# A change to a kernel

A Trainium2 kernel in raw Bass. Each change is traced through the code before it is run; then its result is given, and at the end why.

## The inputs

From the reference program:

~~~python
D_MODEL = 1024
BATCH = 1
SEQ = 256
DEPTH = 2
ATTN_HEADS = 8
HEAD_DIM = 64
ATTN_WIDTH = ATTN_HEADS * HEAD_DIM
CONV_GROUPS = 8
CONV_WIDTH = D_MODEL - ATTN_WIDTH
CONV_KERNEL = 31
MIX_IN = 3 * ATTN_WIDTH + 2 * CONV_WIDTH
ROPE_THETA = 10000.0
MOBA_BLOCK = 256
MOBA_TOPK = 3
MOBA_Q_CHUNK = 32
PEER_HEADS = 8
PEER_NKEYS = 128
PEER_EXPERTS = PEER_NKEYS * PEER_NKEYS
PEER_QDIM = 256
PEER_HALF = PEER_QDIM // 2
PEER_TOPK = 16
PEER_TOK_CHUNK = 128
DEEPNORM_ALPHA = (2 * DEPTH) ** 0.25
DEEPNORM_BETA = (8 * DEPTH) ** -0.25
LN_EPS = 1e-5
kernel_name = "hymba_moba_conformer_peer_deepnorm"
_drawn_inputs = setup_inputs
def setup_inputs(seed: int = 0) -> dict:
    key = jax.random.key(seed)
    ks = jax.random.split(key, 16)
    f32 = jnp.float32
    x = jax.random.normal(ks[0], (BATCH, SEQ, D_MODEL), f32)
    col_scale = jnp.concatenate([
        jnp.ones((2 * ATTN_WIDTH,), f32),
        jnp.full((ATTN_WIDTH,), DEEPNORM_BETA, f32),
        jnp.ones((2 * CONV_WIDTH,), f32)])
    w_in = jax.random.normal(ks[1], (DEPTH, D_MODEL, MIX_IN), f32) * D_MODEL ** -0.5 * col_scale
    conv_w = jax.random.normal(ks[2], (DEPTH, CONV_KERNEL, CONV_WIDTH), f32) * CONV_KERNEL ** -0.5
    conv_b = 0.01 * jax.random.normal(ks[3], (DEPTH, CONV_WIDTH), f32)
    conv_ln_g = 1.0 + 0.01 * jax.random.normal(ks[4], (DEPTH, CONV_WIDTH), f32)
    conv_ln_b = 0.01 * jax.random.normal(ks[5], (DEPTH, CONV_WIDTH), f32)
    w_out = jax.random.normal(ks[6], (DEPTH, D_MODEL, D_MODEL), f32) * D_MODEL ** -0.5 * DEEPNORM_BETA
    ln1_g = 1.0 + 0.01 * jax.random.normal(ks[7], (DEPTH, D_MODEL), f32)
    ln1_b = 0.01 * jax.random.normal(ks[8], (DEPTH, D_MODEL), f32)
    peer_wq = jax.random.normal(ks[9], (DEPTH, D_MODEL, PEER_HEADS * PEER_QDIM), f32) * D_MODEL ** -0.5
    peer_keys = jax.random.normal(ks[10], (DEPTH, PEER_HEADS, 2, PEER_NKEYS, PEER_HALF), f32) * PEER_HALF ** -0.5
    peer_u = jax.random.normal(ks[11], (DEPTH, PEER_EXPERTS, D_MODEL), f32) * D_MODEL ** -0.5
    peer_v = jax.random.normal(ks[12], (DEPTH, PEER_EXPERTS, D_MODEL), f32) * DEEPNORM_BETA
    ln2_g = 1.0 + 0.01 * jax.random.normal(ks[13], (DEPTH, D_MODEL), f32)
    ln2_b = 0.01 * jax.random.normal(ks[14], (DEPTH, D_MODEL), f32)
    return {"x": x, "w_in": w_in, "conv_w": conv_w, "conv_b": conv_b,
            "conv_ln_g": conv_ln_g, "conv_ln_b": conv_ln_b, "w_out": w_out,
            "ln1_g": ln1_g, "ln1_b": ln1_b, "peer_wq": peer_wq, "peer_keys": peer_keys,
            "peer_u": peer_u, "peer_v": peer_v, "ln2_g": ln2_g, "ln2_b": ln2_b}
def setup_inputs(seed=0):
    import zlib
    import numpy as np
    out = dict(_drawn_inputs(seed))
    spreads = {}
    factors = {'conv_b': 2.841, 'conv_ln_g': 3.419, 'conv_ln_b': 3.476}
    for name, (base, spread) in spreads.items():
        noise = np.random.default_rng([zlib.crc32(name.encode()), seed]).standard_normal(out[name].shape)
        drawn = base * np.exp(spread * noise) if base else spread * noise
        out[name] = __import__('jax').numpy.asarray(drawn.astype(out[name].dtype))
    for name, factor in factors.items():
        out[name] = (out[name] * factor).astype(out[name].dtype)
    return out
~~~

## The kernel

This version passes the check below. Parts that the changes do not touch are left out, as marked.

~~~python
from contextlib import ExitStack
import numpy as np
import concourse.bass as bass
from concourse import mybir
P = 128
SEQ, D, DEPTH = 256, 1024, 2
HEADS, DH = 8, 64
AW = HEADS * DH
CW = D - AW
TAPS = 31
PH, NK, TOPK = 8, 128, 16
HC = 2 * PH
# ... lines 13 to 17 left out
TT = SEQ // P
KC = D // P
CT = CW // P
PAIRS = HEADS // 2
HALF = D // 2
AG0 = 0
QKV0 = AG0 + 2 * CT
WO0 = QKV0 + 3 * (KC // 2)
# ... lines 26 to 30 left out
HI_LEAD, LO_LEAD = 3, 2
WHI_LEAD, WLO_LEAD = 2, 1
GROUP = 8
# ... lines 34 to 43 stand in the diff
TOP_GROUPS = 4
AT_START, AT_NORM = (20, 4), (0, 44)
KEEP_X = 5
# ... lines 47 to 54 left out
PARTS = 3
SEG = NK // 2
WIDE, NARROW = 4, 4
# ... lines 58 to 64 stand in the diff
        self.per_layer, self.unit, self.primed = per_layer, unit, primed
        self.one = (self.sem, unit)
    def __call__(self, layer, k):
        return self.sem, (layer * self.per_layer + k + self.primed) * self.unit
class Steps:
    def __init__(self, engine, sem, base, per_turn):
        self.engine, self.sem, self.per_turn = engine, sem, per_turn
# ... lines 72 to 76 left out
    def settle(self, n=None):
        self.engine.wait_ge(self.sem, self.base + (self.n if n is None else n))
    def settle_alone(self, held):
        self.settle()
# ... lines 81 to 83 left out
    def ended(self, turn, turns=1):
        assert turn.n == turn.per_turn, (turn.n, turn.per_turn)
        self.n += turns * turn.n
def build(nc, x_in, stream, keys_t, conv_p, ln_p, rope, causal, x1_dram, out):
# ... lines 88 to 91 left out
    ds = bass.ds
    ctx = ExitStack()
    with ctx:
        start = (nc.sbuf_base + 31) // 32 * 32
        used = [start]
        def place(name, shape, dt=f32, at=None):
            size = int(np.prod(shape[1:])) * (2 if dt == bf16 else 4)
# ... lines 99 to 101 left out
            return nc.alloc_sbuf_tensor_at(name, shape, dt, offset=at)
# ... lines 103 to 112 left out
        ident = place("ident", [P, P])
# ... lines 114 to 124 left out
        assert used[0] <= nc.sbuf_top, used[0]
        h_blocks = h[:, :].rearrange("p (b t) -> p b t", t=SEQ)
        def inside(name, at, shape, dt=f32):
            assert at + int(np.prod(shape[1:])) * 4 <= NK * SEQ * 4
            return place(name, shape, dt, at=act + at)
        ln2_g, ln2_b = inside("ln2_g", 0, [P, D]), inside("ln2_b", 4096, [P, D])
# ... lines 131 to 137 stand in the diff
        sg = inside("sigmoid", 36864, [P, CT, SEQ])
        rstd = inside("conv_rstd", 40960, [P, 2, SEQ])
        q_sb = inside("q_rotated", 43008, [P, TT, AW])
        k_sb = inside("k_rotated", 47104, [P, TT, AW])
        m1, m2 = inside("rope_cos_part", 51200, [P, AW]), inside("rope_sin_part", 53248, [P, AW])
# ... lines 143 to 153 stand in the diff
        qp_t = inside("peer_q_t", 19968, [P, HC, SEQ])
        keys_sb = inside("keys_sb", 67584, [P, HC, NK])
        s_at = (NK * 3 // 4) * SEQ * 4
# ... lines 157 to 177 left out
        def piece(n):
            cut[0] += n
            assert cut[0] <= 160
# ... lines 181 to 184 left out
        bank = [ctx.enter_context(nc.psum_tensor(f"bank{n}", [P, 512], f32)) for n in range(8)]
        acc_banks = bank[0:4]
        ring_banks = bank[4:8]
        ag_banks = [bank[2 * c:2 * c + 2] for c in range(CT)]
        conv_banks = {2: bank[7], 3: bank[6]}
        mean_bank, var_bank, pt_bank, pv_bank = bank[0], bank[1], bank[4], bank[5]
        score_banks = bank[6:8]
        def signal(name, per_layer, unit=1, primed=0):
            return Signal(ctx, nc, name, per_layer, unit, primed)
# ... lines 194 to 205 left out
        conv_in = signal("conv_params_in", 1, 16)
# ... lines 207 to 209 left out
        sig_done, conv_u = signal("sigmoid_done", CT), signal("conv_u", CT)
        rotated, v_done = signal("rotated", 2 * TT), signal("v_done", TT)
        qk_ps, qk_done = signal("qk_t_ps", 4), signal("qk_t_done", 4)
        sc_ps = signal("scores_ps", HEADS)
        masks_made, eps_made = signal("masks_made", 2), signal("eps_made", 1)
        max_done, exp_done = signal("max_done", HEADS), signal("exp_done", 2 * HEADS)
        pr_done, pt_ps = signal("probs_done", HEADS), signal("probs_t_ps", HEADS)
        pt_done, pv_ps = signal("probs_t_done", HEADS), signal("pv_ps", PAIRS)
        mix_hi, mix_lo = signal("mixed_hi", PAIRS), signal("mixed_lo", PAIRS)
        mix_conv_hi, mix_conv = signal("mixed_conv_hi", CT), signal("mixed_conv", CT)
# ... lines 220 to 222 left out
        std_done, normed = signal("conv_std_done", 1), signal("conv_normed", CT)
        silu_done = signal("silu_done", CT)
        ln_meaned, ln_squared = signal("ln_mean", 2 * TT), signal("ln_squares", 2 * TT)
# ... lines 226 to 232 stand in the diff
        best_done, gate_exp = signal("best_done", 1), signal("gate_exp", 1)
        chosen, chosen_ps = signal("chosen", 1), signal("chosen_t_ps", TT)
# ... lines 235 to 250 left out
        def _(sp):
            def load(turn, rows, j):
                sp.wait_ge(*lo_done[j](0, turn))
                sp.dma_start(raw[:, j, :], stream[ds((RING * rows + j) * P, P), :])\
# ... lines 255 to 262 left out
            for layer in range(DEPTH):
                first = layer * turns
                with sp.Fori(first + 1, first + attn) as turn:
                    for j in range(RING):
                        load(turn, turn, j)
                for turn, rows in ((attn, conv), (conv, attn)):
                    for j in range(RING):
                        load(first + turn, first + rows, j)
                with sp.Fori(first + conv + 1, first + turns + (layer + 1 < DEPTH)) as turn:
                    for j in range(RING):
                        load(turn, turn, j)
            for t in range(TT):
                for c in range(2):
                    cols = slice(c * HALF, (c + 1) * HALF)
# ... lines 277 to 281 left out
        def _(pool):
# ... lines 283 to 286 left out
            nc.gpsimd.memset(ident[:, :], 0.0).then_inc(*pool_setup.one)
            pool.wait_ge(*pool_setup(0, 1))
            nc.gpsimd.affine_select(out=tri_f[:, :], in_=tri_f[:, :], compare_op=ALU.is_ge,
                                    fill=MASKED, base=0, pattern=[[-1, P]], channel_multiplier=1)
            nc.gpsimd.affine_select(out=ident[:, :], in_=ident[:, :], compare_op=ALU.not_equal,
# ... lines 292 to 297 stand in the diff
                        ws[:, j, 1, :], h[:, ds(i * (RING * SEQ) + j * SEQ, SEQ)],
                        ws[:, j, 0, :].bitcast(f32), ALU.subtract).then_inc(*wlo_done.one)
# ... lines 300 to 303 left out
        def _(act):
# ... lines 305 to 307 left out
            for layer in range(DEPTH):
                def head(turn, j):
# ... lines 310 to 312 left out
                    nc.scalar.activation(hi[:, j, :], raw[:, j, :], ACT.Copy).then_inc(*hi_done.one)
                def x_heads(done):
                    for c in range(4):
                        act.wait_ge(*xt_ps(layer, done + c + 1))
                        nc.scalar.activation(
                            xt[:, 2 * c:2 * c + 2, 0, :],
                            ring_banks[c][:, :].rearrange("p (k t) -> p k t", k=2), ACT.Copy)\
                          .then_inc(*xt_hi.one)
                def root(which, t):
# ... lines 322 to 327 left out
                    nc.scalar.activation(ln_std[:, t:t + 1], ln_squares[:, t:t + 1], ACT.Sqrt,
                                         scale=1.0 / D, bias=eps[:, :]).then_inc(*ln_root.one)
                if layer == 0:
                    act.wait_ge(*eps_made(0, 1))
                if layer == 0:
                    head(0, AG0)
                x_heads(0)
                for n in range(AG0 + (2 if layer else 1), AG0 + HI_LEAD):
                    head(0, n)
                act.dma_start(conv_sb[:, :, :], conv_p[ds(layer * P, P), :])\
                   .then_inc(*conv_in.one)
                def qk_transposed(c):
                    act.wait_ge(*qk_ps(layer, c + 1))
                    nc.scalar.activation((q_t, k_t)[c // 2][:, 2 * (c % 2):2 * (c % 2) + 2, :],
# ... lines 342 to 349 stand in the diff
                    if (n - AG0) % 2:
# ... lines 351 to 362 stand in the diff
                act.dma_start(ln1_b[:, :], ln_p[ds(layer * 4 + 1, 1), :].to_broadcast([P, D]))\
                   .then_inc(*params_in.one)
                def conv_from_ps(c):
                    act.wait_ge(*conv_ps(layer, c - 1))
                    nc.scalar.activation(acc[:, c, :], conv_banks[c][:, 0:SEQ], ACT.Identity,
                                         scale=1.0, bias=conv_sb[:, c, TAPS:TAPS + 1])\
# ... lines 369 to 375 stand in the diff
                        qk_transposed(1)
                conv_from_ps(3)
                head(0, WO0 - 1)
                def probs_transposed(g):
                    act.wait_ge(*pt_ps(layer, g + 1))
                    nc.scalar.activation(p_t[:, g % PROBS_RING, :], pt_bank[:, 0:3 * P], ACT.Copy)\
                      .then_inc(*pt_done.one)
                def pv_heads(pair):
                    act.wait_ge(*pv_ps(layer, pair + 1))
                    nc.scalar.activation(mixed[:, pair, 0, :], pv_bank[:, 0:SEQ], ACT.Copy)\
                      .then_inc(*mix_hi.one)
                def exps(g):
                    act.wait_ge(*max_done(layer, g + 1))
                    slot = g % PROBS_RING
                    for t, (c0, c1) in enumerate(((0, P), (P, 3 * P))):
                        nc.scalar.activation(pr[:, slot, c0:c1], score_banks[g % 2][:, c0:c1],
                                             ACT.Exp, scale=SCALE,
# ... lines 393 to 406 left out
                for c in range(CT):
                    act.wait_ge(*normed(layer, c + 1))
                    nc.scalar.activation(sq[:, c, :], xc[:, c, :], ACT.Silu,
                                         bias=conv_sb[:, c, TAPS + 2:TAPS + 3],
                                         scale=conv_sb[:, c, TAPS + 1:TAPS + 2])\
                      .then_inc(*silu_done.one)
                    act.wait_ge(*silu_done(layer, c + 1))
                    nc.scalar.activation(mixed[:, PAIRS + c, 0, :], sq[:, c, :], ACT.Copy)\
# ... lines 415 to 418 left out
                for t in range(TT):
                    nc.scalar.activation(v_sb[:, t, :], bank[4 + t][:, :], ACT.Copy)\
# ... lines 421 to 423 left out
                for g in range(HEADS):
                    probs_transposed(g)
                    if g + 2 < HEADS:
# ... lines 427 to 432 left out
                act.dma_start(keys_sb[:, :, :], keys_t[ds(layer * P, P), :]).then_inc(*keys_in.one)
# ... lines 434 to 442 left out
                def score_group(c):
                    for t in range(TT):
                        act.wait_ge(*sp_ps(layer, TT * c + t + 1))
                        at = (t * HC + c * TOP_GROUPS) * NK
                        nc.scalar.activation(s_sb[:, at:at + TOP_GROUPS * NK],
                                             ring_banks[(TT * c + t) % 4][:, :], ACT.Copy)\
                          .then_inc(*s_done.one)
                for n in range(WQ0, U0):
                    head(0, n + HI_LEAD)
                    act.wait_ge(*tile_used(layer, n + 1))
                    nc.scalar.activation(qp_t[:, n - WQ0, :], acc_banks[(n - WQ0) % 4][:, 0:SEQ],
                                         ACT.Copy).then_inc(*qp_done.one)
                    if n == WQ0 + KEEP_X:
                        act.wait_ge(*x1_ready(layer, 2 * TT))
                        for t in range(TT):
                            act.dma_start(x1_dram[t * P:(t + 1) * P, :], x[:, t, :])\
# ... lines 459 to 469 left out
                def u_turn(i, wide=True, first=False, before_last=None, after_first=None):
                    for j in range(RING):
# ... lines 472 to 481 left out
                        nc.scalar.activation(u_block(i, j), ring_banks[j][:, SEQ:2 * SEQ],
                                             ACT.Copy).then_inc(*u_half.one)
# ... lines 484 to 505 left out
                def w_head(i, j):
                    i, j = i + j // RING, j % RING
                    act.wait_ge(*tile_used(layer, RING * i + (V0 + j - RING + 1)))
                    nc.scalar.activation(ws[:, j, 0, :], h[:, ds(i * (RING * SEQ) + j * SEQ, SEQ)],
                                         ACT.Copy).then_inc(*whi_done.one)
                def first_w_heads():
                    act.wait_ge(*w_done(layer, GROUPS))
                    act.wait_ge(*xt_used(layer, 1))
                    for b in range(WHI_LEAD):
                        nc.scalar.activation(ws[:, b, 0, :], h[:, b * SEQ:(b + 1) * SEQ],
                                             ACT.Copy).then_inc(*whi_done.one)
# ... lines 517 to 530 left out
                for t in range(TT):
                    act.dma_start(x[:, t, :], x1_dram[t * P:(t + 1) * P, :]).then_inc(*x1_back.one)
# ... lines 533 to 546 left out
                if layer + 1 < DEPTH:
                    head(0, TILES + AG0)
                    head(0, TILES + AG0 + 1)
                root(1, 1)
        @block.vector
        def _(dve):
# ... lines 553 to 561 left out
            vec.tensor_copy(ident_b[:, :], ident[:, :]).then_inc(*masks_made.one)
# ... lines 563 to 567 left out
            for layer in range(DEPTH):
                step = Steps(dve, dve_steps, layer * DVE_STEPS, DVE_STEPS)
# ... lines 570 to 574 left out
                def add_halves(i, j):
                    dve.wait_ge(*u_half(layer, RING * (i - WIDE_TURN) + (j + 1)))
                    here = h[:, ds(i * (RING * SEQ) + j * SEQ, SEQ)]
                    vec.tensor_tensor(here, ring_banks[j][:, 0:SEQ], here, ALU.add)\
# ... lines 579 to 586 left out
                def layer_norm(which, gain, shift, last):
                    halves = [slice(c * HALF, (c + 1) * HALF) for c in range(2)]
                    def summed(t, c):
                        cols = halves[c]
                        step(vec.scalar_tensor_tensor(
                            res[:, t, cols], x[:, t, cols], ALPHA, acc_banks[2 * t + c][:, :],
                            ALU.mult, ALU.add,
                            accum_out=ln_sum[:, 2 * t + c:2 * t + c + 1]))
                    def centred_gain(t):
                        step.settle()
                        vec.tensor_scalar(ln_mean[:, t:t + 1], ln_sum[:, 2 * t:2 * t + 1],
                                          ln_sum[:, 2 * t + 1:2 * t + 2], -1.0 / D,
                                          ALU.add, ALU.mult).then_inc(*ln_meaned.one)
                        dve.wait_ge(*ln_meaned(layer, TT * which + t + 1))
                        for cols in halves:
                            step(vec.scalar_tensor_tensor(
                                x[:, t, cols], res[:, t, cols], ln_mean[:, t:t + 1],
                                gain[:, cols], ALU.add, ALU.mult))
                    def scaled_shift(t):
                        dve.wait_ge(*ln_root(layer, TT * which + t + 1))
                        step(vec.reciprocal(ln_rstd[:, t:t + 1], ln_std[:, t:t + 1]))
                        step.settle()
                        for cols in halves:
                            vec.scalar_tensor_tensor(
                                x[:, t, cols], x[:, t, cols], ln_rstd[:, t:t + 1],
                                shift[:, cols], ALU.mult, ALU.add).then_inc(*last.one)
# ... lines 613 to 618 left out
                    scaled_shift(0)
                    dve.wait_ge(*tile_used(layer, (WQ0, TILES)[which]))
                    summed(1, 1)
# ... lines 622 to 631 stand in the diff
                        other = [pair for pair in left if pair[1] != tapped[0]]
                        c = max(other or left)[1]
                        n = tap[c]
                        window, weight = u_pad[:, c, n:n + SEQ], conv_sb[:, c, n:n + 1]
                        if n == 0:
                            tap_step[c] = step(vec.tensor_scalar(
# ... lines 638 to 647 stand in the diff
                def rotate(banks, dst, before):
                    for t in range(TT):
                        if before + t:
                            dve.wait_ge(*rotated(layer, before + t))
                        src = banks[t][:, :].rearrange("p (h a d) -> p h a d", a=2, d=DH // 2)
                        cos = rope_sb[:, t, 0, :][:, None, :].to_broadcast([P, HEADS, DH])
                        sin = rope_sb[:, t, 1, :].rearrange("p (a d) -> p a d", a=2)
                        m2v = m2[:, :].rearrange("p (h a d) -> p h a d", a=2, d=DH // 2)
                        step(vec.tensor_tensor(m1[:, :].rearrange("p (h d) -> p h d", d=DH),
                                               banks[t][:, :].rearrange("p (h d) -> p h d", d=DH),
                                               cos, ALU.mult))
                        for a in range(2):
                            step(vec.tensor_tensor(
                                m2v[:, :, a, :], src[:, :, 1 - a, :],
                                sin[:, a, :][:, None, :].to_broadcast([P, HEADS, DH // 2]),
                                ALU.mult))
                        step.settle()
                        vec.tensor_tensor(dst[:, t, :], m1[:, :], m2[:, :], ALU.add)\
                           .then_inc(*rotated.one)
                for m, count in enumerate(DVE_TAPS[0]):
                    rest(0, AG0 + m + LO_LEAD)
                    if m == 2:
                        dve.wait_ge(*conv_in(layer, 1))
                    taps(count, max(1, min(m // 2, 2)))
                    c = m // 2
                    if m % 2:
                        dve.wait_ge(*sig_done(layer, c + 1))
                        step(vec.tensor_tensor(u_pad[:, c, TAPS - 1:TAPS - 1 + SEQ],
                                               ag_banks[c][0][:, 0:SEQ], sg[:, c, :], ALU.mult))
                        step.settle()
# ... lines 678 to 684 stand in the diff
                        rotate(bank[0:2], q_sb, 0)
                step.settle()
                dve.sem_inc(*acc_done.one)
                def row_maxima(g):
# ... lines 689 to 692 left out
                    step.settle()
                    vec.tensor_scalar(neg_max[:, 2 * g:2 * g + 2], row_max[:, 2 * g:2 * g + 2],
                                      -SCALE, None, ALU.mult).then_inc(*max_done.one)
                def normalise(g):
                    dve.wait_ge(*exp_done(layer, 2 * g + 2))
                    step(vec.reciprocal(row_inv[:, 2 * g:2 * g + 2], row_sum[:, 2 * g:2 * g + 2]))
                    step.settle()
                    here = pr[:, g % PROBS_RING]
                    step(vec.tensor_scalar(here[:, 0:P], here[:, 0:P],
                                           row_inv[:, 2 * g:2 * g + 1], None, ALU.mult))
                    vec.tensor_scalar(here[:, P:3 * P], here[:, P:3 * P],
                                      row_inv[:, 2 * g + 1:2 * g + 2], None, ALU.mult)\
# ... lines 705 to 715 left out
                dve.wait_ge(*tile_used(layer, QKV0 + KC))
                rotate(bank[2:4], k_sb, TT)
                dve.wait_ge(*mean_ps(layer, 1))
                vec.tensor_tensor(xc[:, :, :], acc[:, :, :],
                                  mean_bank[:, None, 0:SEQ].to_broadcast([P, CT, SEQ]),
# ... lines 721 to 723 left out
                vec.tensor_scalar(rstd[:, 1, :], var_bank[:, 0:SEQ], EPS, None, ALU.add)\
# ... lines 725 to 727 left out
                step.settle()
                for c in range(CT):
                    vec.tensor_tensor(xc[:, c, :], xc[:, c, :], rstd[:, 1, :], ALU.mult)\
# ... lines 731 to 740 left out
                for g in range(HEADS):
                    if g + 1 < HEADS:
                        normalise(g + 1)
                    if g + 2 < HEADS:
# ... lines 745 to 757 left out
                def more_rests(count):
                    for n in range(made[0], made[0] + count):
# ... lines 760 to 762 left out
                    made[0] += count
                def top16(values, index, src, spare, rests):
                    for r in range(2):
                        this = src if r == 0 else spare
                        low = slice(8 * r, 8 * r + 8)
# ... lines 768 to 792 left out
                for i in range(PH // PAIR_HEADS):
                    for e in range(PAIR_HEADS):
                        g0 = 2 * (PAIR_HEADS * i + e)
                        sums = comb[:, TT * e:TT * e + TT, :]
                        for cols, a0, n_a, n_b in ((slice(0, WIDE_SUMS), 0, WIDE, TOPK),
                                                   (slice(WIDE_SUMS, SUMS), WIDE, TOPK - WIDE,
                                                    NARROW)):
                            first = top_v[:, :, g0, a0:a0 + n_a]
                            second = top_v[:, :, g0 + 1, 0:n_b]
                            shape = [P, TT, n_a, n_b]
# ... lines 803 to 927 left out
                def one_hots(seg, i, k):
                    tok = ds(i * (TURN_GROUPS * GROUP) + k * GROUP, GROUP)
                    shape = [P, GROUP, 3, SEG // 2, 2]
# ... lines 931 to 936 left out
                def gated(seg, i, k):
                    dve.wait_ge(*hot_done(layer, seg * GROUPS + TURN_GROUPS * i + (k + 1)))
                    vec.tensor_tensor(
# ... lines 940 to 945 left out
                        ALU.mult).then_inc(*gated_done.one)
                def gate_block(seg, i, k):
# ... lines 948 to 951 left out
                    vec.tensor_tensor(here, src.rearrange("p (t b) -> p b t", b=SEG), here,
                                      ALU.mult).then_inc(*w_done.one)
# ... lines 954 to 993 left out
        def _(pe):
            mm = nc.tensor.matmul
# ... lines 996 to 999 left out
            for layer in range(DEPTH):
# ... lines 1001 to 1005 left out
                def transpose_x(ready, before, clock_products):
                    for t in range(TT):
                        keep_clock(clock_products[t], t)
                        for c in range(4):
                            if c % 2 == 0:
                                pe.wait_ge(*ready(layer, 2 * t + c // 2 + 1 - before))
                            for k in range(2):
                                last = nc.tensor.transpose(
                                    ring_banks[c][:, k * SEQ + t * P:k * SEQ + (t + 1) * P],
                                    x[:, t, (2 * c + k) * P:(2 * c + k + 1) * P], ident[:, :])
# ... lines 1016 to 1019 left out
                def tile_by_x(slot, dst):
                    for k in range(KC):
                        mm(dst, weight(0, slot, k), xt[:, k, 0, :], start=k == 0, stop=False)
                        mm(dst, weight(0, slot, k), xt[:, k, 1, :], start=False, stop=False)
                        last = mm(dst, weight(1, slot, k), xt[:, k, 0, :], start=False,
                                  stop=k == KC - 1)
                    last.then_inc(*tile_used.one)
                def first_by_x(n0, dsts, before):
                    for n, dst in enumerate(dsts, n0):
                        pe.wait_ge(*hi_done(layer, n + 1))
                        for k in range(KC):
                            if n == n0 and k % 2 == 0:
                                pe.wait_ge(*xt_hi(layer, before + k // 2 + 1))
                            mm(dst, weight(0, n % RING, k), xt[:, k, 0, :], start=k == 0,
                               stop=False)
                    for n, dst in enumerate(dsts, n0):
                        for k in range(KC):
                            if n == n0 and k % 2 == 0:
                                pe.wait_ge(*xt_lo(layer, before + k // 2 + 1))
                            mm(dst, weight(0, n % RING, k), xt[:, k, 1, :], start=False,
                               stop=False)
                        pe.wait_ge(*lo_done[n % RING](layer, n // RING + 1))
                        for k in range(KC):
                            last = mm(dst, weight(1, n % RING, k), xt[:, k, 0, :], start=False,
                                      stop=k == KC - 1)
                        last.then_inc(*tile_used.one)
                def tokens_by_tile(t, slot, stationary, chunks, banks, first, final):
                    for n, (k, col, c) in enumerate(chunks):
                        dst, cols = banks[c][:, :], slice(col, col + HALF)
                        begin = first and n < len(banks)
                        end = final and n >= len(chunks) - len(banks)
                        mm(dst, stationary(0, t, k), hi[:, slot, cols], start=begin, stop=False)
                        mm(dst, stationary(0, t, k), lo[:, slot, cols], start=False, stop=False)
                        last = mm(dst, stationary(1, t, k), hi[:, slot, cols], start=False,
                                  stop=end)
                    return last
                def by_tile(slot, stationary, chunks, banks, first, final):
                    for t in range(TT):
                        last = tokens_by_tile(t, slot, stationary, chunks, banks[t], first, final)
# ... lines 1059 to 1082 left out
                def qk_transposed(c):
                    src = (q_sb, k_sb)[c // 2]
                    pe.wait_ge(*rotated(layer, 2 if c < 2 else 4))
                    for k in range(2):
                        pair = 2 * (c % 2) + k
                        for t in range(TT):
                            last = nc.tensor.transpose(
                                acc_banks[c][:, k * SEQ + t * P:k * SEQ + (t + 1) * P],
                                src[:, t, pair * P:(pair + 1) * P], ident[:, :])
                    last.then_inc(*qk_ps.one)
                early = 2 if layer else 1
                first_by_x(AG0, [ag_banks[0][e][:, 0:SEQ] for e in range(early)], 0)
# ... lines 1095 to 1110 stand in the diff
                    by_tile(n % RING, x_part, [(2 * m, 0, 0), (2 * m + 1, HALF, 0)],
                            [[bank[2 * g]], [bank[2 * g + 1]]], m == 0, m == 3)
                for m in range(KC):
# ... lines 1114 to 1123 stand in the diff
                def scores(g):
                    if g >= 2:
                        pe.wait_ge(*exp_done(layer, 2 * (g - 1)))
                    dst = score_banks[g % 2]
                    rows = slice(DH * (g % 2), DH * (g % 2) + DH)
                    mm(dst[:, 0:P], ident_b[:, :], tri[:, :], start=True, stop=False)
                    mm(dst[:, 0:P], q_t[rows, g // 2, 0:P], k_t[rows, g // 2, 0:P],
                       start=False, stop=True)
                    mm(dst[:, P:3 * P], q_t[rows, g // 2, P:2 * P], k_t[rows, g // 2, :],
                       start=True, stop=False)
                    mm(dst[:, 2 * P:3 * P], ident_b[:, :], tri[:, :], start=False, stop=True)\
                      .then_inc(*sc_ps.one)
                def probs_transposed(g):
# ... lines 1137 to 1139 left out
                    for c in range(3):
                        last = nc.tensor.transpose(pt_bank[:, c * P:(c + 1) * P],
                                                   pr[:, g % PROBS_RING, c * P:(c + 1) * P],
                                                   ident[:, :])
                    last.then_inc(*pt_ps.one)
                def weighted_values(pair):
                    if pair:
                        pe.wait_ge(*mix_lo(layer, pair))
                    for e in range(2):
                        g = 2 * pair + e
                        pe.wait_ge(*pt_done(layer, g + 1))
                        rows, cols = slice(DH * e, DH * e + DH), slice(g * DH, (g + 1) * DH)
                        mm(pv_bank[rows, 0:SEQ], v_sb[:, 0, cols],
                           p_t[:, g % PROBS_RING, 0:2 * P], start=True, stop=False)
                        last = mm(pv_bank[rows, P:SEQ], v_sb[:, 1, cols],
                                  p_t[:, g % PROBS_RING, 2 * P:3 * P], start=False, stop=True)
                    last.then_inc(*pv_ps.one)
                def conv_project(c, t):
                    n = WO0 + c
                    pe.wait_ge(*mix_conv(layer, c + 1))
                    pe.wait_ge(*lo_done[n % RING](layer, n // RING + 1))
                    last = tokens_by_tile(t, n % RING, mixed_part,
                                          [(PAIRS + c, 0, 0), (PAIRS + c, HALF, 1)],
                                          model_banks[t], c == 0, False)
                    if t == TT - 1:
                        last.then_inc(*tile_used.one)
                qkv_tile(WO0 - 4)
                pe.wait_ge(*qk_done(layer, 2))
                pe.wait_ge(*conv_out(layer, 2))
                pe.wait_ge(*acc_done(layer, 1))
                for c in range(CT):
                    last = mm(mean_bank[:, 0:SEQ], ones[:, :], acc[:, c, :], start=c == 0,
                              stop=c == CT - 1)
# ... lines 1173 to 1177 left out
                for c in range(CT):
                    last = mm(var_bank[:, 0:SEQ], ones[:, :], sq[:, c, :], start=c == 0,
                              stop=c == CT - 1)
                last.then_inc(*var_ps.one)
                pe.wait_ge(*qk_done(layer, 4))
                scores(0)
# ... lines 1184 to 1189 stand in the diff
                    if g + 2 < HEADS:
# ... lines 1191 to 1197 stand in the diff
                        weighted_values(PAIRS - 1)
                    pe.wait_ge(*mix_lo(layer, c + 1))
                    pe.wait_ge(*lo_done[n % RING](layer, n // RING + 1))
                last_tiles(attention_ready, lambda part, t, c: mixed_part(part, t, c))
                def key_scores(c):
                    pe.wait_ge(*qp_done(layer, TOP_GROUPS * (c + 1)))
                    pe.wait_ge(*keys_in(layer, 1))
                    for t in range(TT):
                        if c >= 2:
                            pe.wait_ge(*s_done(layer, TT * (c - 2) + t + 1))
                        for k in range(TOP_GROUPS):
                            g = TOP_GROUPS * c + k
                            last = mm(ring_banks[(TT * c + t) % 4][:, k * NK:(k + 1) * NK],
# ... lines 1211 to 1228 left out
                def wide_u_tile(i, j, bank_free, last_of_x=False):
                    u_ready(i, j)
                    pe.wait_ge(*bank_free)
                    dst = ring_banks[j]
                    for k in range(KC):
                        w_hi, w_lo = hi[:, j, k * P:(k + 1) * P], lo[:, j, k * P:(k + 1) * P]
                        both = xt[:, k, :, :].rearrange("p s t -> p (s t)")
                        if k:
                            mm(dst[:, 0:SEQ], w_lo, xt[:, k, 0, :], start=False, stop=False)
                        last = mm(dst[:, :], w_hi, both, start=k == 0, stop=k == KC - 1)
                        if k == 0:
                            last = mm(dst[:, 0:SEQ], w_lo, xt[:, k, 0, :], start=False, stop=False)
# ... lines 1241 to 1246 left out
                def gate_matrices(seg, i, k):
                    pe.wait_ge(*gated_done(layer, seg * GROUPS + TURN_GROUPS * i + (k + 1)))
                    pe.wait_ge(*w_done(layer, seg * GROUPS + TURN_GROUPS * i + (k - 1)))
                    for t in range(GROUP):
                        dst = (acc_banks, ring_banks)[seg][k % 2][:, t * SEG:(t + 1) * SEG]
                        for part in range(PARTS):
                            last = mm(dst, one_hot[:, t, SEG:], gated_a[:, part, t, :],
# ... lines 1254 to 1270 left out
                for t in range(TT):
                    for c, src in enumerate((e1, e2, gate)):
                        last = nc.tensor.transpose(
                            bank[t][:, c * P:(c + 1) * P],
                            src[:, t].rearrange("p g k -> p (g k)"), ident[:, :])
# ... lines 1276 to 1311 left out
    both = np.stack([np.concatenate([cos, cos], 1), np.concatenate([-sin, sin], 1)], 1)
# ... lines 1313 to 1316 left out
def kernel(x, w_in, conv_w, conv_b, conv_ln_g, conv_ln_b, w_out, ln1_g, ln1_b,
# ... lines 1318 to 1321 left out
    L = DEPTH
# ... lines 1323 to 1330 left out
    conv_p = np.concatenate([np.asarray(conv_w), np.asarray(conv_b)[:, None],
                             np.asarray(conv_ln_g)[:, None], np.asarray(conv_ln_b)[:, None]], 1)
    conv_p = conv_p.reshape(L, TAPS + 3, CT, P).transpose(0, 3, 2, 1).reshape(L * P, -1)
# ... lines 1334 to 1343 left out
    x1_dram = nc.dram_tensor("x1_kept", (SEQ, D), mybir.dt.float32, kind="Internal").ap()
# ... lines 1345 to 1347 left out
~~~

## The check

Each version is built for the chip and then run in the instruction-level simulator with its race detector on. The run must end, and the outputs must be finite and agree with the reference within bounds. A version can fail by a data race, a semaphore race, a deadlock, NaN or inf, wrong values, a read of memory that it has not written, or a refusal by the build. The simulator fills memory that was never written with NaN and refuses most reads of bytes that still belong to an earlier tile.

## Change 1, to the kernel above

~~~diff
--- before.py
+++ after.py
@@ -34,10 +34,14 @@
 GROUPS = SEQ // GROUP
 GROUP_TILES = NK // 2 // GROUPS
 TURN_GROUPS = RING // GROUP_TILES
-PE_SHARE = 8
-DVE_TAPS = ((0, 0, 3, 2, 4, 3, 4, 3), (9, 9, 9, 8, 8, 5, 9, 9))
-PE_TAPS = (5, 5, 5, 5, 5, 5, 5, 4)
-assert sum(map(sum, DVE_TAPS)) == 3 * TAPS - PE_SHARE and sum(PE_TAPS) == TAPS + PE_SHARE
+SHIFTS, SHIFTED = 4, 2
+STRIP = P // SHIFTS
+STEPS_OF_TAPS = (TAPS + SHIFTS - 1) // SHIFTS
+REACH = SHIFTS * (STEPS_OF_TAPS - 1) + SEQ
+WINDOW = 288
+DVE_TAPS = ((0, 0, 3, 2, 4, 3, 4, 3), (7, 7, 7, 7, 6, 0, 5, 4))
+assert sum(map(sum, DVE_TAPS)) == (CT - SHIFTED) * TAPS
+assert SHIFTS * STEPS_OF_TAPS == TAPS + 1 and REACH + SHIFTS - 1 <= WINDOW
 PROBS_RING = 4
 TURNS = NK // RING
 LAST = TURNS - 1
@@ -58,7 +62,7 @@
 WIDE_SUMS = WIDE * TOPK
 SUMS = WIDE_SUMS + (TOPK - WIDE) * NARROW
 assert (WIDE + 1) * (NARROW + 1) > TOPK
-DVE_STEPS = 493
+DVE_STEPS = 471
 class Signal:
     def __init__(self, ctx, nc, name, per_layer, unit=1, primed=0):
         self.sem = ctx.enter_context(nc.semaphore(name))
@@ -131,7 +135,7 @@
         ln1_g, ln1_b = inside("ln1_g", 8192, [P, D]), inside("ln1_b", 12288, [P, D])
         rope_sb = inside("rope_sb", 16384, [P, TT, 2, DH])
         conv_sb = inside("conv_sb", 18944, [P, CT, TAPS + 3])
-        u_pad = inside("u_pad", 19968, [P, CT, 288])
+        u_pad = inside("u_pad", 19968, [P, CT, WINDOW])
         acc = inside("conv_acc", 24576, [P, CT, SEQ])
         xc = inside("conv_centred", 28672, [P, CT, SEQ])
         sq = inside("conv_squares", 32768, [P, CT, SEQ])
@@ -143,11 +147,14 @@
         v_sb = inside("v", 55296, [P, TT, AW])
         q_t = inside("q_t", 59392, [P, PAIRS, SEQ])
         k_t = inside("k_t", 63488, [P, PAIRS, SEQ])
-        diag2 = inside("tap_diagonals_2", 67584, [P, PE_SHARE, P])
+        four_taps = inside("four_taps_of_strips", 68608, [P, SHIFTS, 2 * (TAPS + 3) - SHIFTS])
+        strip_sum = inside("sum_over_shifts", 69632, [P, STRIP])
+        strip_half = inside("half_sum_over_shifts", 69760, [P, 2, STRIP])
         tri_f = inside("causal_f", 67584, [P, P])
         pr = inside("probs", 73728, [P, PROBS_RING, 3 * P])
         p_t = inside("probs_t", 79872, [P, PROBS_RING, 3 * P])
-        diag = inside("tap_diagonals", 86016, [P, TAPS, P])
+        shifted = inside("shifted_u", 86016, [P, SHIFTED, SHIFTS, WINDOW])
+        spread = inside("spread_taps", 95232, [P, SHIFTED, SHIFTS, STEPS_OF_TAPS, STRIP])
         mixed = inside("mixed", 104448, [P, KC, 2, SEQ], f32r)
         res = inside("residual", 120832, [P, TT, D])
         ln_spare = inside("ln_squares_unused", 86016, [P, D])
@@ -226,7 +233,12 @@
         ln_root = signal("ln_root", 2 * TT)
         x1_ready = signal("x1_ready", 2 * TT)
         x1_kept, x1_back = signal("x1_in_dram", TT, 16), signal("x1_back", TT, 16)
-        diags_made, conv_ps = signal("tap_diagonals_made", TAPS + PE_SHARE), signal("conv_ps", 2)
+        u_kept = signal("u_in_dram", SHIFTED, 16)
+        shifted_in = signal("shifted_u_in", SHIFTED * SHIFTS, 16)
+        four_taps_in = signal("four_taps_in", SHIFTS, 16)
+        tail_cleared = signal("last_tap_cleared", 1)
+        halves_summed, strips_summed = signal("half_sums", 2), signal("strip_sums", 1)
+        spread_made, conv_ps = signal("spread_taps_made", SHIFTED), signal("conv_ps", 2)
         conv_out = signal("conv_ps_out", 2)
         qp_done, sp_ps = signal("peer_q_done", HC), signal("peer_scores_ps", TT * 4)
         s_done = signal("peer_scores_done", TT * 4)
@@ -292,6 +304,30 @@
                                     fill=1.0, base=0, pattern=[[-1, P]], channel_multiplier=1)\
               .then_inc(*consts_made.one)
             for layer in range(DEPTH):
+                def diagonal(s):
+                    strip = slice(s * STRIP, (s + 1) * STRIP)
+                    return ident[:, strip]
+                pool.wait_ge(*four_taps_in(layer, SHIFTS))
+                for n in range(2):
+                    nc.gpsimd.tensor_tensor(strip_half[:, n, :], diagonal(2 * n),
+                                            diagonal(2 * n + 1), ALU.add)\
+                      .then_inc(*halves_summed.one)
+                pool.wait_ge(*halves_summed(layer, 2))
+                nc.gpsimd.tensor_tensor(strip_sum[:, :], strip_half[:, 0, :], strip_half[:, 1, :],
+                                        ALU.add).then_inc(*strips_summed.one)
+                pool.wait_ge(*strips_summed(layer, 1))
+                past = slice(SHIFTS * (STEPS_OF_TAPS - 1), 2 * (TAPS + 3) - SHIFTS, TAPS + 3)
+                nc.gpsimd.memset(four_taps[(SHIFTS - 1) * STRIP:, :, past], 0.0)\
+                  .then_inc(*tail_cleared.one)
+                pool.wait_ge(*tail_cleared(layer, 1))
+                for n in range(SHIFTED):
+                    first = n * (TAPS + 3)
+                    steps = slice(first, first + SHIFTS * (STEPS_OF_TAPS - 1) + 1, SHIFTS)
+                    shape = [P, SHIFTS, STEPS_OF_TAPS, STRIP]
+                    nc.gpsimd.tensor_tensor(
+                        spread[:, n], four_taps[:, :, steps][:, :, :, None].to_broadcast(shape),
+                        strip_sum[:, None, None, :].to_broadcast(shape), ALU.mult)\
+                      .then_inc(*spread_made.one)
                 def w_rest(i, j):
                     pool.wait_ge(*whi_done(layer, RING * i + (j + 1)))
                     nc.gpsimd.tensor_tensor(
@@ -342,8 +378,19 @@
                                          acc_banks[c][:, :]
                                          .rearrange("p (k t) -> p k t", k=2),
                                          ACT.Copy).then_inc(*qk_done.one)
-                diagonals = ([(diag2, 2, tap) for tap in range(PE_SHARE)]
-                             + [(diag, 3, tap) for tap in range(TAPS)])
+                def kept_columns(n, s=0, width=WINDOW):
+                    return x1_dram[0:P, n * WINDOW + s:n * WINDOW + s + width]
+                def keep_u(n):
+                    act.wait_ge(*conv_u(layer, CT - SHIFTED + n + 1))
+                    act.dma_start(kept_columns(n), u_pad[:, CT - SHIFTED + n, :])\
+                       .then_inc(*u_kept.one)
+                def load_shifted(n):
+                    act.wait_ge(*u_kept(layer, n + 1))
+                    for s in range(SHIFTS):
+                        act.dma_start(shifted[s * STRIP:(s + 1) * STRIP, n, :, 0:REACH],
+                                      kept_columns(n, s, REACH)
+                                      .rearrange("(b c) t -> c b t", c=STRIP))\
+                           .then_inc(*shifted_in.one)
                 for n in range(AG0, QKV0):
                     head(0, n + HI_LEAD)
                     c = (n - AG0) // 2
@@ -351,12 +398,19 @@
                         act.wait_ge(*tile_used(layer, n + 1))
                         nc.scalar.activation(sg[:, c, :], ag_banks[c][1][:, 0:SEQ],
                                              ACT.Sigmoid).then_inc(*sig_done.one)
-                    if n == AG0 + 1:
-                        act.wait_ge(*conv_in(layer, 1))
-                    for dst, c, tap in diagonals[6 * (n - AG0 - 1):6 * (n - AG0)] if n > AG0 else ():
-                        nc.scalar.activation(dst[:, tap, :], ident[:, :], ACT.Copy,
-                                             scale=conv_sb[:, c, tap:tap + 1])\
-                          .then_inc(*diags_made.one)
+                    if n == AG0 + 3:
+                        for s in range(SHIFTS):
+                            first = (CT - SHIFTED) * (TAPS + 3) + s
+                            act.dma_start(
+                                four_taps[s * STRIP:(s + 1) * STRIP, :, :],
+                                conv_p[ds(layer * P, P),
+                                       first:first + 2 * (TAPS + 3) - SHIFTS]
+                                .rearrange("(b c) n -> c b n", c=STRIP))\
+                               .then_inc(*four_taps_in.one)
+                    if n == QKV0 - 1:
+                        keep_u(0)
+                load_shifted(0)
+                keep_u(1)
                 act.dma_start(rope_sb[:, :, :, :], rope).then_inc(*params_in.one)
                 act.dma_start(ln1_g[:, :], ln_p[ds(layer * 4, 1), :].to_broadcast([P, D]))\
                    .then_inc(*params_in.one)
@@ -369,7 +423,9 @@
                       .then_inc(*conv_out.one)
                 for m in range(KC):
                     head(0, QKV0 + m + HI_LEAD)
-                    if m == 2:
+                    if m == 0:
+                        load_shifted(1)
+                    if m == 4:
                         conv_from_ps(2)
                     if m == KC - 1:
                         qk_transposed(0)
@@ -622,10 +678,11 @@
                     centred_gain(1)
                     scaled_shift(1)
                 step(vec.memset(u_pad[:, :, 0:TAPS - 1], 0.0))
+                step(vec.memset(u_pad[:, :, TAPS - 1 + SEQ:WINDOW], 0.0))
                 rest(0, AG0)
                 x_rests(0)
                 rest(0, AG0 + 1)
-                tap, tap_step, tapped = [0, 0, PE_SHARE], [0, 0, 0], [0]
+                tap, tap_step, tapped = [0, 0], [0, 0], [0]
                 def taps(count, chunks):
                     for _ in range(count):
                         left = [(TAPS - tap[c], c) for c in range(chunks) if tap[c] < TAPS]
@@ -638,10 +695,7 @@
                                 acc[:, c, :], window, weight, conv_sb[:, c, TAPS:TAPS + 1],
                                 ALU.mult, ALU.add))
                         else:
-                            if c == 2 and n == PE_SHARE:
-                                dve.wait_ge(*conv_out(layer, 1))
-                            else:
-                                step.settle(tap_step[c])
+                            step.settle(tap_step[c])
                             tap_step[c] = step(vec.scalar_tensor_tensor(
                                 acc[:, c, :], window, weight, acc[:, c, :], ALU.mult, ALU.add))
                         tap[c], tapped[0] = n + 1, c
@@ -678,7 +732,7 @@
                         dve.sem_inc(*conv_u.one)
                 for m, count in enumerate(DVE_TAPS[1]):
                     rest(0, QKV0 + m + LO_LEAD)
-                    taps(count, 2 if m < 2 else 3)
+                    taps(count, 2)
                     if m == 5:
                         dve.wait_ge(*params_in(layer, 3))
                         dve.wait_ge(*tile_used(layer, QKV0 + 4))
@@ -1095,16 +1149,16 @@
                 for n in range(AG0 + early, QKV0):
                     pe.wait_ge(*lo_done[n % RING](layer, n // RING + 1))
                     tile_by_x(n % RING, ag_banks[(n - AG0) // 2][(n - AG0) % 2][:, 0:SEQ])
-                conv_work = ([(2, tap, diag2, PE_SHARE) for tap in range(PE_SHARE)]
-                             + [(3, tap, diag, TAPS) for tap in range(TAPS)])
-                tapped = [0]
-                def conv_taps(count):
-                    for c, tap, weights, n in conv_work[tapped[0]:tapped[0] + count]:
-                        last = mm(conv_banks[c][:, 0:SEQ], weights[:, tap, :],
-                                  u_pad[:, c, tap:tap + SEQ], start=tap == 0, stop=tap == n - 1)
-                        if tap == n - 1:
-                            last.then_inc(*conv_ps.one)
-                    tapped[0] += count
+                def conv_chunk(n):
+                    pe.wait_ge(*spread_made(layer, n + 1))
+                    pe.wait_ge(*shifted_in(layer, SHIFTS * (n + 1)))
+                    dst = conv_banks[CT - SHIFTED + n]
+                    for k in range(STEPS_OF_TAPS):
+                        for b in range(SHIFTS):
+                            last = mm(dst[b * STRIP:(b + 1) * STRIP, 0:SEQ], spread[:, n, b, k, :],
+                                      shifted[:, n, b, SHIFTS * k:SHIFTS * k + SEQ],
+                                      start=k == 0, stop=k == STEPS_OF_TAPS - 1)
+                    last.then_inc(*conv_ps.one)
                 def qkv_tile(n):
                     g, m = (n - QKV0) // 4, (n - QKV0) % 4
                     pe.wait_ge(*lo_done[n % RING](layer, n // RING + 1))
@@ -1114,10 +1168,8 @@
                     if m % 4 == 0:
                         pe.wait_ge(*conv_u(layer, m // 4 + 1))
                     qkv_tile(QKV0 + m)
-                    if m == 0:
-                        pe.wait_ge(*conv_u(layer, CT))
-                        pe.wait_ge(*diags_made(layer, TAPS + PE_SHARE))
-                    conv_taps(PE_TAPS[m])
+                    if m in (2, 4):
+                        conv_chunk(m // 2 - 1)
                     if m == KC - 2:
                         qk_transposed(0)
                         qk_transposed(1)
@@ -1184,6 +1236,7 @@
                 scores(1)
                 qkv_tile(WO0 - 2)
                 qkv_tile(WO0 - 1)
+                conv_project(0, 0)
                 pe.wait_ge(*v_done(layer, TT))
                 for g in range(HEADS):
                     probs_transposed(g)
@@ -1191,7 +1244,8 @@
                         scores(g + 2)
                     if g >= 2 and g % 2 == 0:
                         weighted_values(g // 2 - 1)
-                    conv_project(g // TT, g % TT)
+                    if g + 1 < HEADS:
+                        conv_project((g + 1) // TT, (g + 1) % TT)
                 def attention_ready(c):
                     n = WO0 + CT + c
                     if c == 1:
~~~

### Trace

1. The diff, in order.
 - Constants: taps of chunks 2 and 3 leave DVE and the diagonals for `SHIFTS`=4, `STRIP`=32, `STEPS_OF_TAPS`=8, `REACH`=284, `WINDOW`=288. `DVE_STEPS` goes 493 to 471.
 - Buffers: `diag2` and `diag` go. `four_taps`, `strip_sum`, `strip_half`, `shifted` and `spread` come.
 - Signals: `u_kept`, `shifted_in`, `four_taps_in`, `tail_cleared`, `halves_summed`, `strips_summed`, `spread_made`.
 - Pool: builds `spread` each layer.
 - Act: stores `u_pad` chunks to `x1_dram`, reloads them shifted, loads `four_taps`; `conv_from_ps(2)` moves to m=4.
 - DVE: clears the `u_pad` tail; taps cover two chunks.
 - PE: `conv_chunk` at m=2 and m=4 on banks 7 and 6; `conv_project` moves one place earlier.

2. Placement. `four_taps` holds 4×64×4=1024 bytes, 68608..69632. `strip_sum` ends at 69760 and `strip_half` at 70016. `tri_f` ends at 68096 and `pr` starts at 73728. `shifted` is 2·4·288·4=9216, 86016..95232. `spread` is 2·4·8·32·4=8192, ending at 103424, below `mixed` at 104448. `keys_sb` and `ln_spare` share bytes but belong to later phases. No overlap among live buffers appears.

3. DVE counts. The taps are 19+43=62=2·31, so the assert holds. Old taps totalled 85, a drop of 23; one memset step is added, so 493−23+1=471. The tail memset covers columns 286..287, and `step.settle()` precedes each `conv_u`, so `keep_u` reads written bytes.

4. Is the arithmetic right? For s=3, `first`=71 and the width is 64, ending at 135 of 136 columns. `four_taps` on strip s, column n·34+4k, is tap s+4k. At s=3, k=7 that would be column 31, the bias; `past` gives columns 28 and 62, zeroed from partition 96. Summing the four identity strips gives delta(c,c'). `spread` at (s,c),b,k,c' is tap(b·32+c, s+4k)·delta. `shifted` at strip s holds u(b·32+c, s+t). The product sums u(t+s+4k) over all taps. The last moving slice is 28..284, within `REACH`, and the DRAM read ends at 3+284=287. Values and bounds close.

5. Are the operands legal? Pool touches only SBUF. Its `ALU.mult` has three free dimensions. The matmuls have K=128, M=32, N=256 and start at output partitions 0, 32, 64, 96. Each b has its own `start` at k=0. The Trainium skill's PSUM page says zero regions are per bank and 32-partition quadrant, so the four interleaved groups do not clear each other.

6. PE no longer waits `conv_u(layer, CT)` before writing bank 7. Is the c=3 sigmoid still reading bank 7? At m=2 `qkv_tile` waits for `lo_done` of tile QKV0+2. DVE makes it in `rest(0, QKV0 + m + LO_LEAD)` at m=0, after the whole first tap loop, which includes `sig_done(layer, 4)` and the settled product from bank 6. Both banks are free. QKV tiles use banks 0 to 3 here. `scores` on 6 and 7 still come behind `conv_out(layer, 2)`.

7. DRAM reuse. In layer 0 the `x1_dram` store follows `x1_ready`, which lies beyond PE's full `shifted_in` wait at chunk 1 and the conv results. In layer 1 `keep_u` follows `conv_u`, which follows the norm that uses the returned x; that norm's wait on `x1_back` is in left-out lines.

8. Can Act block? `keep_u(0)` at n=7 needs `conv_u` 3, from `sig_done` 3 at n=5, already issued. `keep_u(1)` needs `sig_done` 4, issued at n=7 before it. Act's `conv_from_ps(2)` at m=4 needs `conv_chunk(0)`, whose loads were issued before m=1 and whose Pool work needs only `four_taps_in`. No cycle is printed.

9. `conv_project(0, 0)` now precedes `probs_transposed(0)`. It needs `mix_conv` 1 and `lo_done` of WO0. The Act silu loop precedes its v copies, so mixing does not wait for this PE step. The eight calls are (0,0),(0,1)..(3,1), each once. Where Act and DVE prepare tile WO0 is left out, so that part cannot be decided.

10. `four_taps_in`: four DMAs per layer, waited only at 64 and then 128, the whole total. The next layer's batch is issued on Act behind `conv_from_ps`, which needs PE's `conv_chunk` and so Pool's `spread_made`, so only these increments can meet the wait.

11. `u_kept`: `keep_u(0)` adds 16, and `load_shifted(0)` waits for 16 on Act before `keep_u(1)` is issued. The second wait is 32. Each threshold has one set of increments.

12. `shifted_in`: unit 16, eight DMAs per layer. `load_shifted(0)` issues four, total 64. Act then does `keep_u(1)`, three parameter DMAs and `head(0, QKV0 + 3)`, and at m=0 `load_shifted(1)` waits `u_kept` at 32 and issues four more on the same semaphore. PE's `conv_chunk(0)` waits `shifted_in(layer, 4)`, which is 64 in layer 0 and 192 in layer 1. Does anything hold the second batch until the first has landed? `u_kept` tracks the DRAM stores only. `head` concerns raw and hi slots; no printed line on Act waits on `shifted_in`.

13. The second batch is not held behind PE either: it is issued at Act m=0, needing only `conv_u` 4 and the store, while PE waits at m=2. So three DMAs of chunk 0 (48) plus one of chunk 1 (16) can make 64, with a strip of `shifted[:, 0]` still unwritten. The Trainium skill's DMA page says completion is not FIFO per issuing engine, and that two in-flight DMAs sharing one semaphore can satisfy a wait meant for the first. The sole common queue gives no closure.

14. Chunk 1 waits for 128, all eight, and is sound. The fault lies in the wait at 64, met by increments of either batch, in both layers. Arithmetic, space, banks and step counts hold. The remaining doubts are whether the detector regards same-queue DMA increments as ordered, and the unseen head of WO0. The forecast is a semaphore race at PE's first `shifted_in` wait.

Verdict before the run: it fails with a semaphore race (chance of passing: 36 in 100).

### Result

The version passed the check.

## Why change 1 passed

A near version failed with a data race:

~~~text
RaceCondition: Serialization hazard (Pool instruction with Q7 core 6 writing SBUF partitions 96-111 then Pool instruction with Q7 core 0 writing SBUF partitions 96-111): the earlier instruction is Pool instruction #14 and engine Pool is only synchronized with Pool instructions through #13 when the current instruction issues; two Q7 cores both reading, or both writing, the same 16 SBUF partitions at the same time can corrupt data and hang the Pool engine (seen on trn2 hardware). Make the Pool engine wait for the earlier instruction's completion before it issues the current one.
Earlier instruction:
[cut]
~~~

From that version to this one:

~~~diff
--- before.py
+++ after.py
@@ -316,8 +316,8 @@
                 nc.gpsimd.tensor_tensor(strip_sum[:, :], strip_half[:, 0, :], strip_half[:, 1, :],
                                         ALU.add).then_inc(*strips_summed.one)
+                pool.wait_ge(*strips_summed(layer, 1))
                 past = slice(SHIFTS * (STEPS_OF_TAPS - 1), 2 * (TAPS + 3) - SHIFTS, TAPS + 3)
                 nc.gpsimd.memset(four_taps[(SHIFTS - 1) * STRIP:, :, past], 0.0)\
                   .then_inc(*tail_cleared.one)
-                pool.wait_ge(*strips_summed(layer, 1))
                 pool.wait_ge(*tail_cleared(layer, 1))
                 for n in range(SHIFTED):
~~~

The riskiest place is the Pool setup of `spread`. The add into `strip_sum[:, :]` starts at partition 0, so core 6 serves 96-111. The following `memset(four_taps[(SHIFTS - 1) * STRIP:, :, past], 0.0)` starts at partition 96, so core 0 serves 96-111. No byte is shared, yet two cores write the same 16 partitions. `pool.wait_ge(*strips_summed(layer, 1))` now stands between them, and `tail_cleared(layer, 1)` separates the memset from the `spread` products, which start at 0 again.

In the near version the `strips_summed` wait stood after the memset. Its message names cores 6 and 0 writing 96-111, with Pool synchronized only through #13. The earlier instruction, #14, is likely the `strip_sum` add, since `halves_summed(layer, 2)` covers what precedes it. The deciding rule comes from the message, with cores counted from the operand's start partition.

The shared `shifted_in` is held too. The second batch waits for `u_kept` 32 (64 in layer 1), which needs the store of `keep_u(1)`, issued on Act after the first batch. That store spans 128 partitions and rows, hence all 16 engines. The Trainium skill's DMA page says each engine's increment lands only after its earlier writes. How the checker models this is not printed.

On a chip. No chip run of this version is shown, and a pass in the simulator leaves that open.

The trace in hindsight. The forecast was wrong. Step 12 said "`u_kept` tracks the DRAM stores only", and step 13 built the mixture of 48 and 16 on it. Step 12 placed `keep_u(1)` between `load_shifted(0)` and `load_shifted(1)`, but neither step asked what its completion implies. The printed order on Act, the 128-row shape of `kept_columns(n)` and the strongly ordered increment show the first batch landed before the second is issued. The non-FIFO warning concerns a later DMA on fewer engines; this later store uses all 16. Step 14's claim that the wait at 64 can be met by increments of either batch falls with them.

Step 5 said only "Pool touches only SBUF" and checked dimensions. No step set the start partitions of neighbouring Pool instructions side by side, 0 for `strip_sum` and 96 for the memset, so the wait that decides the near version went unmentioned. The counts in steps 2, 3, 4 and 10 hold on recount.

To carry over. When DMA batches share a semaphore, check whether a waited-on DMA between them, on the same queue and using all 16 engines, proves the first batch landed.
